# A change to a kernel

A Trainium2 kernel in raw Bass. Each change is traced through the code before it is run; then its result is given, and at the end why.

## The inputs

From the reference program:

~~~python
D_MODEL = 1024
BATCH = 1
SEQ = 512
DEPTH = 1
DEC_BATCH = 8
DEC_SEQ = 1
PAST_LEN = 256
PAGE_SIZE = 128
HEAD_DIM = 64
H_FOX = 8
H_NSA = 8
H_KV = 2
GQA_GROUP = H_NSA // H_KV
W_FOX = H_FOX * HEAD_DIM
W_NSA = H_NSA * HEAD_DIM
W_KV = H_KV * HEAD_DIM
D_FF = 2816
CMP_STRIDE = 16
CMP_LEN = 32
CMP_RATIO = CMP_LEN // CMP_STRIDE
CMP_HIDDEN = HEAD_DIM
SLC_LEN = 64
SLC_TOPN = 16
WINDOW = 512
ROPE_THETA = 10000.0
Q_BLOCK = 128
EPS = 1e-6
NEG = -1e30
FORCE_SCORE = 1e4
N_PAGES = PAST_LEN // PAGE_SIZE
N_POOL = (5 * DEC_BATCH * N_PAGES + 3) // 4
WIN_BUF = min(WINDOW, PAST_LEN)
IN_SPLITS = (W_FOX, W_FOX, W_FOX, H_FOX, W_NSA, 6 * W_KV, 3 * H_NSA)
IN_COLS = W_FOX * 3 + H_FOX + W_NSA + 6 * W_KV + 3 * H_NSA
kernel_name = 'hymba_fox_nsa_macaron_decode_step'
~~~

The reference program's inputs, by name, type and shape:

~~~text
x_prompt: float32 [1, 512, 1024]
x_sample: float32 [8, 1, 1024]
cache_fox_kv: float32 [1, 20, 128, 2, 8, 64]
cache_fox_logf: float32 [1, 20, 128, 8]
cache_nsa_kv: float32 [1, 20, 128, 4, 2, 64]
state_nsa_win_kv: float32 [1, 8, 256, 2, 2, 64]
page_table: int32 [8, 2]
g_ffn1_pre: float32 [1, 1024]
w_ffn1_gate: float32 [1, 1024, 2816]
w_ffn1_up: float32 [1, 1024, 2816]
w_ffn1_down: float32 [1, 2816, 1024]
g_ffn1_post: float32 [1, 1024]
g_mix_pre: float32 [1, 1024]
w_in: float32 [1, 1024, 2848]
b_fox_f: float32 [1, 8]
w_cmpk_1: float32 [1, 2048, 64]
w_cmpk_2: float32 [1, 64, 64]
pe_cmpk: float32 [1, 32, 64]
w_cmpv_1: float32 [1, 2048, 64]
w_cmpv_2: float32 [1, 64, 64]
pe_cmpv: float32 [1, 32, 64]
g_fox_out: float32 [1, 512]
g_nsa_out: float32 [1, 512]
w_out: float32 [1, 1024, 1024]
g_mix_post: float32 [1, 1024]
g_ffn2_pre: float32 [1, 1024]
w_ffn2_gate: float32 [1, 1024, 2816]
w_ffn2_up: float32 [1, 1024, 2816]
w_ffn2_down: float32 [1, 2816, 1024]
g_ffn2_post: float32 [1, 1024]
~~~

## The kernel

This version passes the check below. Parts that the changes do not touch are left out, as marked.

~~~python
from contextlib import ExitStack
import numpy as np
import concourse.bass as bass
from concourse import mybir
F32 = mybir.dt.float32
F32R = mybir.dt.float32r
BF16 = mybir.dt.bfloat16
I32 = mybir.dt.int32
ALU = mybir.AluOpType
ACT = mybir.ActivationFunctionType
AX = mybir.AxisListType
P = 128
D_MODEL, SEQ, DEC, PAST, PAGE = 1024, 512, 8, 256, 128
TOK = SEQ + DEC
HALF = TOK // 2
DH, HF, HN, HKV = 64, 8, 8, 2
D_FF = 2816
CMP_STRIDE, CMP_LEN = 16, 32
# ... lines 19 to 22 left out
SCALE = DH ** -0.5
# ... lines 24 to 30 left out
XLEN = SEQ + DEC * PAST + CMP_LEN
N_WIN = (XLEN - CMP_LEN) // CMP_STRIDE + 1
KCMP = NEWK + N_CMP_S
ROWS = DEC * HF
# ... lines 35 to 38 left out
BURST_AT = 60
TILES = (["fg"] + ["fq"] * 4 + ["fk"] * 4 + ["fv"] * 4
         + ["nq"] * 4 + ["cmpk", "slck", "wink", "cmpv", "slcv", "winv"])
NB1 = 13
NPROJ = len(TILES)
ROPED = ("nq", "cmpk", "slck", "wink")
AUXED = ROPED + ("fg", "fv", "slcv", "winv")
STACKED = ("fq", "nq", "fk", "slck", "wink")
# ... lines 47 to 58 left out
def const_columns():
    at, out = 0, {}
# ... lines 61 to 72 left out
def transfers():
    out, k = [], 0
    for f in (1, 2):
        part = []
        for kind, g, size, _, gates in ffn_phases():
# ... lines 78 to 85 left out
def of_kind(j, kinds):
    return sum(t in kinds for t in TILES[:j])
PAIRS = 48
PT_SLOTS = 8
def unit(v):
    if v < 4 * HF:
        return True, 2 * (v // 8) + v % 2, 0, v // 2 % 4, v // 8
    w = v - 4 * HF
    return False, 2 * (w // 16) + w % 2, w // 8 % 2, w // 2 % 4, 4 + w // 16
# ... lines 95 to 98 left out
        self.kind, self.g, self.size, before, gates = phase
# ... lines 100 to 114 left out
def layer_kernel(nc, I, O):
    with ExitStack() as ctx:
        made = {}
        def sem(name):
            if name not in made:
                made[name] = ctx.enter_context(nc.semaphore(name))
            return made[name]
# ... lines 122 to 136 left out
            def put(self, name, shape, dt):
                here = self.at
                size = int(np.prod(shape[1:])) * (2 if dt == BF16 else 4)
                self.at += -(-size // 32) * 32
                assert self.at <= self.end, (name, self.at, self.end)
                return nc.alloc_sbuf_tensor_at(name, shape, dt, offset=here)
# ... lines 143 to 149 left out
        identb = fixed.put("identb", [P, P], BF16)
        causalb = fixed.put("causalb", [P, P], BF16)
        selb = fixed.put("selb", [P, HF * P], BF16)
        cumb = fixed.put("cumb", [P, SEQ], BF16)
# ... lines 154 to 164 left out
        H = dense.put("H", [P, KT, TOK], F32)
        xh0 = dense.at
        XH = dense.put("XH", [P, KT, TOK], F32R)
        xl0 = dense.at
        XL = dense.put("XL", [P, KT, TOK], F32R)
        w_at = dense.at
# ... lines 171 to 182 left out
        SQ = ffn.put("SQ", [P, 2, TOK], F32)
        ACC = ffn.put("ACC", [P, TOK], F32)
# ... lines 185 to 193 stand in the diff
        PTS = att.put("PTS", [P, PT_SLOTS, QT, P], F32)
        t0 = att.at
        TR = att.put("TR", [P, 4, TOK], F32)
        r0 = att.at
        PR = att.put("PR", [P, 4, SEQ], F32)
        att.at = r0 + 4 * tile_b
        v_new = att.put("v_new", [DEC, 768], F32)
        HID = [att.put("HIDK", [P, N_WIN], F32), att.put("HIDV", [P, N_WIN], F32)]
        W2 = att.put("W2", [P, 2, P], F32)
        rope = Region(r0, 4 * tile_b)
        RO = rope.put("RO", [P, 2, TOK], F32)
# ... lines 205 to 208 left out
        cum_hi = fgr.put("cum_hi", [P, SEQ], BF16)
# ... lines 210 to 218 left out
        SCT = cs.put("SCT", [P, 2, SEQ], F32)
        SCM = cs.put("SCM", [P, QT, HN, 32], F32)
        PC = cs.put("PC", [P, QT, HN, 32], F32)
        PCT = cs.put("PCT", [P, 2, SEQ], F32)
# ... lines 223 to 229 stand in the diff
        cinv = cv.put("cinv", [P, QT, HN], F32)
        VF = [nc.alloc_sbuf_tensor_at("VF0", [P, 8, 512], F32, offset=xh0),
              nc.alloc_sbuf_tensor_at("VF1", [P, 8, 512], F32, offset=xl0)]
        dq = Region(q0, 32768)
        PZ = [None, None, dq.put("PZW", [P, NPG, DEC * ROWS], F32)]
        SC = [None, None, dq.put("SW", [ROWS, NEWK], F32)]
# ... lines 236 to 244 left out
        EN = dp.put("EN", [ROWS, HKV, DH], F32)
# ... lines 246 to 265 left out
        ps = ctx.enter_context(nc.psum_tensor("ps", [P, 8, 512], F32))
# ... lines 267 to 286 left out
        for d, (_, _, k, n) in enumerate(dmas):
            for j in range(n):
                where[k + j] = (d, j)
        D_F = (0, len(dmas) - FFN_STEPS)
        IT_F = (0, IT_F2)
        def item_width(k):
# ... lines 293 to 295 left out
            for kind, g, size, before, _ in ffn_phases():
# ... lines 297 to 304 left out
        def splitter(eng, part):
            def write(k, par, slot, count, j, width):
                if not isinstance(k, int) or k >= 2:
                    eng.wait_ge(used, k - 1)
                if part == "hi":
                    eng.wait_ge(w_raw[slot], count)
                    nc.scalar.copy(WH[:, par, 0:width], RAW[:, slot, j, 0:width]).then_inc(w_hi, 1)
                else:
                    eng.wait_ge(w_hi, k + 1)
                    nc.vector.tensor_tensor(WL[:, par, 0:width], RAW[:, slot, j, 0:width],
                                            WH[:, par, 0:width], ALU.subtract).then_inc(w_lo, 1)
# ... lines 316 to 327 left out
        def stored_sem(j):
            name, n = STORED[j]
            if name == "nsa" and n < 2:
                return f"nsa{n}_stored"
# ... lines 332 to 337 stand in the diff
        def scale_p(eng, tensor_scalar, u):
            fox, h, br, i, _ = unit(u)
            W = P * (i + 1)
            eng.wait_ge(sem("att_inv"), u + 1)
            c = 3 * h + 1 + br
# ... lines 343 to 348 stand in the diff
            return sum(scaled_by(v) == scaled_by(u) for v in range(u + 1))
        def turn_out(eng, copy, w, name):
            i = unit(w)[3]
# ... lines 352 to 354 left out
            copy(PTS[:, w % PT_SLOTS, 0:i + 1, :],
# ... lines 356 to 358 left out
        def _(sp):
# ... lines 360 to 363 left out
            def stream(first, count):
                for d in range(first, first + count):
# ... lines 366 to 372 left out
            def stream_ffn(f, skip):
                for phase in ffn_phases():
                    kind, g, size, before, _ = phase
                    first = D_F[f] + before
                    if not (skip and before == 0):
                        stream(first, 2)
                    name, idx, k, _ = dmas[first + 2]
                    width = I["w_" + name].shape[-1]
                    with sp.Fori(0, (size - 4) // 2) as i:
                        for j in (0, 1):
                            d = first + 2 + j
# ... lines 384 to 411 left out
            for n in (0, 1):
# ... lines 413 to 417 left out
                sp.dma_start(X[n][:, SEQ + DEC * PAST:XLEN], I["pe"][n]).then_inc(sem(f"cmp_in{n}"), 16)
                sp.wait_ge(sem(f"nsa{n}_stored"), 16)
                sp.dma_start(X[n][:, 0:SEQ], O["nsa"][n, :, 0:SEQ]).then_inc(sem(f"cmp_in{n}"), 16)
# ... lines 421 to 425 left out
            sp.wait_ge(sem("cmp_hid"), 1)
# ... lines 427 to 462 left out
        def _(act):
# ... lines 464 to 493 left out
            def ffn(f, s):
                def body(st):
# ... lines 496 to 510 left out
                    if st.kind == "gu":
                        act.wait_ge(sem("hid"), since("hid", f, st.gate + 1))
                        nc.scalar.copy(row(UH, st.m), HT[:, st.par, :]).then_inc(sem("hid_hi"), 1)
# ... lines 514 to 528 left out
            def stacks(j):
                kind = TILES[j]
                if kind not in STACKED:
                    return
# ... lines 533 to 548 stand in the diff
                if j in STORED:
                    name, n = STORED[j]
                    src = RO[:, of_kind(j, ROPED) % 2, :] if TILES[j] in ROPED else TR[:, j % 4, :]
                    act.dma_start(O[name][n], src).then_inc(sem(stored_sem(j)), 16)
            def late_part(j):
                kind = TILES[j]
                if kind in ROPED:
                    act.wait_ge(sem("roped"), of_kind(j, ROPED) + 1)
                    stacks(j)
                    store(j)
                elif kind in AUXED:
                    act.wait_ge(sem("turned"), of_kind(j, AUXED) + 1)
                    turned = ps[:, 4, :].rearrange("p (a n) -> p a n", a=QT)
                    if kind == "fg":
                        nc.scalar.activation(gates[:, :, :], turned[:, :, 0:24], ACT.Sigmoid)
                        act.wait_ge(sem("new_cleared"), 1)
                        nc.scalar.activation(fg_new[0:24, :], TR[0:24, 0, SEQ:TOK], ACT.Sigmoid).then_inc(
                            sem("turned_out"), 1)
                        return
                    c = 128 * of_kind(j, ("fv",)) if kind == "fv" else 128 * ("slcv", "winv").index(kind)
                    nc.scalar.copy(VT[:, :, c:c + P], turned)
                    n = c if kind == "fv" else 512 + c
                    nc.scalar.copy(v_new[:, n:n + P], ps[0:DEC, 5, 0:P]).then_inc(sem("turned_out"), 1)
# ... lines 572 to 578 left out
            def forget_out():
# ... lines 580 to 582 left out
                nc.scalar.copy(fg_new[32:40, :], LF[4][32:40, SEQ:TOK]).then_inc(sem("lf_new"), 1)
            def project(j0, j1):
                for j in range(j0, j1):
                    if j + 2 < NPROJ:
                        split(IT_PROJ + j + 2)
                    act.wait_ge(sem("projected"), j + 1)
                    kind = TILES[j]
                    if kind != "fg" and kind not in ROPED:
# ... lines 591 to 599 left out
            def pair_out(t):
                act.wait_ge(sem("att_pv"), pairs_until(t))
# ... lines 602 to 608 stand in the diff
                        if v >= 4:
                            act.wait_ge(sem("att_turned"), v - 3)
# ... lines 611 to 621 stand in the diff
                        pair_out(pairs.pop(0))
                for t in pairs:
                    pair_out(t)
            project(0, NB1)
            attention(0, 4 * HF, range(4))
            project(NB1, NPROJ)
            for n in (0, 1):
# ... lines 629 to 652 stand in the diff
                act.wait_ge(sem("cmp_back"), g + 1)
                nc.scalar.copy(PCT[:, g, :], ps[:, 6 + g, :]).then_inc(sem("cmp_pct"), 1)
            for n, (a, b) in enumerate(((0, NEWK), (0, NEWK), (0, NEWK), (NEWK, KCMP))):
                act.wait_ge(sem("d_max"), (1, 3, 4, 4)[n])
                dst = SC[n] if n < 3 else SC[1]
                src = SC[0][:, :] if n == 0 else ps[0:ROWS, 3 if n == 2 else 2, a:b]
                nc.scalar.activation(dst[:, a:b], src, ACT.Exp, bias=dmax[:, n:n + 1],
                                     accum_out=dsum[:, n:n + 1]).then_inc(sem("d_exp"), 1)
            for n in range(3):
                act.wait_ge(sem("d_turned"), n + 1)
                for g in range(NPG):
                    act.wait_ge(sem(f"pz_cleared{n}"), 1)
                    q = nc.scalar.copy(view(PZ[n][:, g, :], 0, [[ROWS + HF, DEC], [1, HF]]),
# ... lines 666 to 699 left out
        def _(dve):
# ... lines 701 to 706 left out
            def low(s, name, t):
                dve.wait_ge(sem("xhi"), since("xhi", s, t + 1))
                src = OT if s == "o" else H
                nc.vector.scalar_tensor_tensor(out=XL[:, t, :], in0=src[:, t, :], scalar=gain(name, t),
                                               in1=XH[:, t, :], op0=ALU.mult, op1=ALU.subtract).then_inc(
# ... lines 712 to 718 left out
            def after(s, name):
                dve.wait_ge(sem("yrstd"), since("yrstd", s, 1))
                for t in range(KT + 2):
                    if t < KT:
# ... lines 723 to 725 left out
                        nc.vector.tensor_tensor(UT[:, t % 2, :], Y[:, t, :], GT[:, 0, :], ALU.mult).then_inc(
# ... lines 727 to 735 left out
            def ffn(f, s):
                def body(st):
                    k = st.M * 2 + IT_F[f]
                    if st.kind == "gu":
                        dve.wait_ge(used, k + 1)
                        nc.vector.tensor_tensor(two(GT[:, st.par, :]), halves(0), two(R1[:, :]),
                                                ALU.mult).then_inc(sem("evac"), 1)
                        split_behind(f, st, 0)
                        dve.wait_ge(used, k + 2)
                        nc.vector.tensor_tensor(two(UT[:, st.par, :]), halves(1), two(R1[:, :]),
                                                ALU.mult).then_inc(sem("evac"), 1)
# ... lines 747 to 751 left out
                        nc.vector.tensor_tensor(HT[:, st.par, :], ST[:, st.par, :], UT[:, st.par, :],
                                                ALU.mult).then_inc(sem("hid"), 1)
# ... lines 754 to 771 left out
            def rope_part(j):
                r = of_kind(j, ROPED)
                dve.wait_ge(sem("turned"), of_kind(j, AUXED) + 1)
                if r >= 1:
                    dve.wait_ge(sem("roped"), r)
                nc.vector.tensor_tensor(two(RS[:, :]), halves(3), two(sin), ALU.mult).then_inc(
                    sem("rope_sin"), 1)
                dve.wait_ge(sem("rope_sin"), r + 1)
                dve.wait_ge(sem("rope_cos"), r + 1)
# ... lines 781 to 807 stand in the diff
                bias = gains[r, KT * len(GAINS):KT * len(GAINS) + 1]
                link(nc.vector.tensor_scalar(LF[0][r, :], TR[r, 0, :], bias, None, ALU.add))
                nc.vector.scalar_tensor_tensor(out=LF[1][r, :], in0=LF[0][r, :], scalar=-1.0, in1=LF[0][r, :],
                                               op0=ALU.mult, op1=ALU.max).then_inc(sem("lf_abs"), 1)
            def forget_gates():
                r = slice(32, 32 + HF)
                dve.wait_ge(sem("lf_ln"), 1)
                nc.vector.scalar_tensor_tensor(out=LF[4][r, :], in0=LF[0][r, :], scalar=0.0, in1=LF[3][r, :],
                                               op0=ALU.min, op1=ALU.subtract).then_inc(sem("lf_done"), 1)
            def forget_sums(step):
                r = slice(32, 32 + HF)
                if step == 0:
                    dve.wait_ge(sem("lf_done"), 1)
                    link(nc.vector.tensor_tensor_scan(LF[1][r, 0:SEQ], view(ones[r, :], 0, [[0, SEQ]]),
                                                      LF[4][r, 0:SEQ], 0.0, ALU.mult, ALU.add))
                elif step == 1:
                    link(nc.vector.tensor_copy(cum_hi[r, :], LF[1][r, 0:SEQ]))
                    dve.wait_ge(sem("new_cleared"), 1)
                    nc.vector.tensor_copy(cumb[0:HF, :], LF[1][r, 0:SEQ])
                elif step == 2:
                    link(nc.vector.tensor_tensor(LF[2][r, 0:SEQ], LF[1][r, 0:SEQ], cum_hi[r, :], ALU.subtract))
                    link(nc.vector.tensor_copy(cumb[r, :], LF[2][r, 0:SEQ]))
                else:
                    link(nc.vector.tensor_tensor(LF[3][r, 0:SEQ], LF[2][r, 0:SEQ], cumb[r, :], ALU.subtract))
                    nc.vector.tensor_copy(cumb[64:64 + HF, :], LF[3][r, 0:SEQ]).then_inc(sem("cum_ready"), 1)
            def cast_constants():
                dve.wait_ge(sem("late_in"), 16)
                nc.vector.tensor_copy(identb[:, :], ident)
                nc.vector.tensor_copy(causalb[:, :], late[:, 0:P])
                nc.vector.tensor_copy(selb[:, :], late[:, P:P + HF * P]).then_inc(sem("bf_ready"), 1)
            def project(j0, j1):
                for j in range(j0, j1 + 1):
                    if j < j1:
                        dve.wait_ge(used, IT_PROJ + j + 1)
                        if j >= 4:
# ... lines 843 to 848 stand in the diff
                                dve.wait_ge(sem("turned_out"), 1)
                        nc.vector.tensor_tensor(two(TR[:, j % 4, :]), halves(j % 2), two(R1[:, :]),
                                                ALU.mult).then_inc(sem("projected"), 1)
                    if j > j0 and TILES[j - 1] in ROPED:
                        rope_part(j - 1)
                    if j < min(j1, NPROJ - 2):
                        split(IT_PROJ + j + 2)
                    if j < j1:
                        dve.wait_ge(sem("projected"), j + 1)
                        if TILES[j] not in ROPED:
# ... lines 859 to 865 left out
                        elif j == 7:
                            cast_constants()
# ... lines 868 to 874 stand in the diff
                        nc.vector.reduce_max(row_max[:, v:v + 1], ps[:, score_bank(v), 0:W], AX.X,
                                             negate=True).then_inc(sem("att_max"), 1)
                    u = v - 1
                    if u0 <= u < u1:
                        dve.wait_ge(sem("att_exp"), u + 1)
                        nc.vector.reciprocal(row_inv[:, u:u + 1], row_sum[:, u:u + 1]).then_inc(
                            sem("att_inv"), 1)
                        if unit(u)[3] >= DVE_SCALES:
                            scale_p(dve, nc.vector.tensor_scalar, u)
                    if v == BURST_AT:
                        dve.wait_ge(sem("cmp_hid"), 1)
# ... lines 886 to 892 stand in the diff
            dve.wait_ge(sem("lf_stored"), 16)
            dve.wait_ge(sem("lf_new"), 1)
            attention(0, 4 * HF)
            project(NB1, NPROJ)
            dve.wait_ge(sem("turned_out"), of_kind(NPROJ, ("fg", "fv", "slcv", "winv")))
            attention(4 * HF, 96)
            dve.wait_ge(sem("qb_cleared"), 1)
            for h in range(HF):
                part = slice(64 * (h % 2), 64 * (h % 2) + 64)
                kv = slice(64 * (h // 4), 64 * (h // 4) + 64)
                nc.vector.tensor_copy(view(QBF[part, h // 2, :], h, [[ROWS + HF, DEC]]), fq_new[part, h // 2, :])
                q = nc.vector.tensor_copy(view(QBN[kv, :], h, [[ROWS + HF, DEC]]), nq_new[part, h // 2, :])
# ... lines 905 to 917 stand in the diff
                q = nc.vector.tensor_copy(VCZ[32 * (h % 4):32 * (h % 4) + 32, h // 2,
                                              64 * (h % 2):64 * (h % 2) + 64],
# ... lines 920 to 929 left out
            nc.vector.tensor_tensor(SCM[:, :, :, :], SCM[:, :, :, :], by_row(cmax), ALU.subtract).then_inc(
# ... lines 931 to 934 left out
            link(nc.vector.tensor_tensor(cinv[:, :, :], view(gates[:, :, :], 0, [[24, QT], [3, HN]]),
                                         csum[:, :, :], ALU.mult))
            link(nc.vector.tensor_tensor(PC[:, :, :, :], PC[:, :, :, :], by_row(cinv), ALU.mult))
            nc.vector.tensor_tensor(PC[:, :, :, :], PC[:, :, :, :], by_tile("cok"), ALU.mult).then_inc(
# ... lines 939 to 942 left out
            for t in range(4):
                dve.wait_ge(sem("cmp_pv"), t + 1)
                dve.wait_ge(sem("att_out"), 8)
                nc.vector.tensor_tensor(OT[:, 4 + t, 0:SEQ], OT[:, 4 + t, 0:SEQ], ps[:, 1 + t, :],
# ... lines 947 to 953 left out
            link(nc.vector.tensor_tensor(GB[:, :, :], view(ps[0:ROWS, 1, :], 0, [[DEC, 4], [1, DEC]]),
                                         view(const("is_b")[0:ROWS, :], 0, [[0, 4], [1, DEC]]), ALU.mult))
# ... lines 956 to 963 left out
            for n, bank, a, b in ((1, 2, 0, NEWK), (3, 2, NEWK, KCMP), (2, 3, 0, NEWK)):
                dve.wait_ge(sem("d_scored"), bank - 1)
                nc.vector.reduce_max(dmax[:, n:n + 1], ps[0:ROWS, bank, a:b], AX.X, negate=True).then_inc(
                    sem("d_max"), 1)
            for n, (buf, a, b) in enumerate(((0, 0, NEWK), (1, 0, NEWK), (2, 0, NEWK), (1, NEWK, KCMP))):
# ... lines 969 to 972 left out
                nc.vector.tensor_scalar(SC[buf][:, a:b], SC[buf][:, a:b], dinv[:, n:n + 1], gate,
                                        ALU.mult, **times).then_inc(sem("d_p"), 1)
# ... lines 975 to 979 left out
            nc.vector.tensor_tensor(PCX[:, :, 0:N_CMP_S],
                                    view(SC[1][:, NEWK:KCMP], 0, [[0, DEC], [1, N_CMP_S]]),
                                    view(const("is_b")[0:ROWS, :], 0, [[1, DEC], [0, N_CMP_S]]),
                                    ALU.mult).then_inc(sem("d_pn"), 1)
# ... lines 984 to 1010 left out
            for t in range(9):
                if t < 8:
                    dve.wait_ge(sem("orstd"), t // 4 + 1)
                    nc.vector.tensor_tensor(OT[:, t, :], OT[:, t, :], OR[:, t // 4, :], ALU.mult).then_inc(
# ... lines 1015 to 1026 left out
        def _(pool):
            nc.gpsimd.memset(fg_new[:, :], 0.0)
            nc.gpsimd.memset(cumb[:, :], 0.0).then_inc(sem("new_cleared"), 1)
# ... lines 1030 to 1039 left out
            def ffn(f, s):
                def body(st):
                    if st.kind == "gu":
                        pool.wait_ge(sem("hid_hi"), since("hid_hi", f, st.gate + 1))
                        nc.gpsimd.tensor_tensor(row(UL, st.m), HT[:, st.par, :], row(UH, st.m),
                                                ALU.subtract).then_inc(sem("hid_lo"), 1)
# ... lines 1046 to 1048 left out
            def project(j0, j1):
                for j in range(j0, j1):
                    if TILES[j] in ROPED:
                        r = of_kind(j, ROPED)
                        pool.wait_ge(sem("projected"), j + 1)
                        if r >= 1:
                            pool.wait_ge(sem("roped"), r)
                        nc.gpsimd.tensor_tensor(RC[:, :], TR[:, j % 4, :], cos, ALU.mult).then_inc(
                            sem("rope_cos"), 1)
            def attention(u0, u1):
                for u in range(u0, u1):
                    if unit(u)[3] < DVE_SCALES:
# ... lines 1061 to 1063 left out
            project(NB1, NPROJ)
            pool.wait_ge(used, IT_OUT)
            nc.gpsimd.memset(QBF[:, :, :], 0.0)
# ... lines 1067 to 1073 stand in the diff
            nc.gpsimd.memset(PZ[2][:, :, :], 0.0).then_inc(sem("pz_cleared2"), 1)
            pool.wait_ge(sem("cmp_pv"), 4)
            nc.gpsimd.memset(PZ[1][:, :, :], 0.0).then_inc(sem("pz_cleared1"), 1)
# ... lines 1077 to 1080 left out
        def _(pe):
# ... lines 1082 to 1084 left out
            def products(par, n, xh, xl, slot, first=True, last=True, kt0=0, arrived=None):
                for kt in range(n):
                    if arrived:
                        arrived(kt)
                    cols = slice(kt * P, kt * P + P)
                    for p, (w, x) in enumerate(((WH, xh), (WH, xl), (WL, xh))):
                        for half in (0, 1):
                            q = nc.tensor.matmul(ps[:, 2 * slot + half, 0:HALF], w[:, par, cols],
                                                 x[:, kt0 + kt, half * HALF:(half + 1) * HALF],
                                                 start=first and kt == 0 and p == 0,
                                                 stop=last and kt == n - 1 and p == 2)
                q.then_inc(used, 1)
            def all_partitions(src, slot, start=True, stop=True):
                for half in (0, 1):
                    q = nc.tensor.matmul(ps[:, 2 * slot + half, 0:HALF], ones,
                                         src[:, half * HALF:(half + 1) * HALF], start=start, stop=stop)
                return q
            def keep_warm(count, bank=7):
                for _ in range(count):
                    nc.tensor.matmul(ps[:, bank, :], cumb[:, 0:P], cumb[:, :], start=True, stop=True)
# ... lines 1105 to 1121 left out
            def ffn(f, before, s):
                def body(st):
                    k = st.M * 2 + IT_F[f]
                    known = st.number
                    if st.kind == "gu":
                        first = known == 0 and st.g == 0
# ... lines 1128 to 1144 left out
                    for e in (0, 1):
# ... lines 1146 to 1149 left out
                        products((IT_F[f] + e) % 2, n, UH, UL, st.par, first=e == 0, last=e == 1, kt0=e * n,
# ... lines 1151 to 1157 left out
            def turn(j):
                kind = TILES[j]
                if kind not in AUXED:
                    return
                src = TR[:, j % 4, :]
                pe.wait_ge(sem("projected"), j + 1)
                if kind in ROPED:
                    if of_kind(j, ROPED):
                        pe.wait_ge(sem("rope_sin"), of_kind(j, ROPED))
                    for half in (0, 1):
                        q = nc.tensor.matmul(ps[:, 6 + half, 0:HALF], const("rot"),
                                             src[:, half * HALF:(half + 1) * HALF], start=True, stop=True)
                    q.then_inc(sem("turned"), 1)
                    return
                n = of_kind(j, ("fg", "fv", "slcv", "winv"))
                if n:
                    pe.wait_ge(sem("turned_out"), n)
                if kind != "fg":
                    nc.tensor.transpose(ps[0:DEC, 5, 0:P], src[:, SEQ:TOK], ident)
                for i in range(QT):
                    q = nc.tensor.transpose(ps[:, 4, i * P:i * P + P], src[:, i * P:i * P + P], ident)
                q.then_inc(sem("turned"), 1)
            def project(j0, j1):
                for j in range(j0, j1):
# ... lines 1182 to 1185 left out
                    products((IT_PROJ + j) % 2, KT, XH, XL, j % 2, arrived=arrived)
                    if j > j0:
# ... lines 1188 to 1208 stand in the diff
                if w >= 2:
                    pe.wait_ge(sem("att_odd_out" if w % 2 else "att_even_out"), w // 2)
                for kb in range(i + 1):
                    q = nc.tensor.transpose(ps[:, 4 + w % 2, kb * P:kb * P + P],
                                            PR[:, w % 4, kb * P:kb * P + P], ident)
                q.then_inc(sem("att_turned"), 1)
            def weigh(n):
                pe.wait_ge(sem("att_even_out"), n + 1)
                pe.wait_ge(sem("att_odd_out"), n + 1)
                fox, _, br, i, t = unit(2 * n)
                first = br == 0 and i == 0
                if first and t >= 2:
                    pe.wait_ge(sem("att_out"), t - 1)
                for kb in range(i + 1):
                    for j in (0, 1):
                        h = unit(2 * n + j)[1]
                        c = h * DH if fox else br * P + (h // 4) * DH
                        q = nc.tensor.matmul(ps[64 * j:64 * j + 64, 6 + t % 2, i * P:i * P + P], VT[:, kb, c:c + DH],
                                             PTS[:, (2 * n + j) % PT_SLOTS, kb, :], start=first and kb == 0,
                                             stop=i == QT - 1 and kb == i and (fox or br == 1),
                                             skip_group_check=True)
                q.then_inc(sem("att_pv"), 1)
# ... lines 1231 to 1237 stand in the diff
                        r, c = slice(64 * kv, 64 * kv + 64), slice(64 * n, 64 * n + 64)
                        q = nc.tensor.matmul(ps[c, 4 + kv, 0:N_WIN], W1[n][r, j, r],
                                             view(X[n][r, :], j, [[CMP_STRIDE, N_WIN]]),
# ... lines 1241 to 1260 stand in the diff
            pe.wait_ge(sem("bf_ready"), 1)
            attention(0, 4 * HF)
# ... lines 1263 to 1269 stand in the diff
            pe.wait_ge(sem("w2_in"), 16)
            pe.wait_ge(sem("cmp_gelu"), 1)
            nc.tensor.matmul(ps[:, 0, 0:N_WIN - 1], W2[:, 0, :], HID[0][:, 0:N_WIN - 1],
                             start=True, stop=True).then_inc(sem("cmp_kv"), 1)
            pe.wait_ge(sem("cmp_gelu"), 2)
            nc.tensor.matmul(ps[0:32, 1, 0:P], HID[1][:, 0:32], W2[:, 1, :],
# ... lines 1276 to 1292 stand in the diff
                    q = nc.tensor.transpose(ps[:, 4 + i // 2, (i % 2) * 256 + g * P:(i % 2) * 256 + g * P + P],
                                            SCT[:, g, i * P:i * P + P], ident)
# ... lines 1295 to 1407 left out
        for part in range(3):
# ... lines 1409 to 1419 left out
def lay_out(x):
# ... lines 1421 to 1434 left out
    for f in (1, 2):
# ... lines 1436 to 1438 left out
        for g, size in enumerate(GROUPS):
            part = items(down[r:r + size * P])
# ... lines 1441 to 1443 left out
    fox = 3 * HF * DH
    nq = fox + HF
    kv = nq + HN * DH
# ... lines 1447 to 1478 left out
def kernel(**inputs):
# ... lines 1480 to 1490 left out
    fox = got["fox"].reshape(2, HF, DH, TOK).transpose(3, 0, 1, 2)
# ... lines 1492 to 1494 left out
    old = got["win_old"].reshape(DEC, PAST, 2, HKV, DH)
# ... lines 1496 to 1503 left out
~~~

## The check

Each version is built for the chip and then run in the instruction-level simulator with its race detector on. The run must end, and the outputs must be finite and agree with the reference within bounds. A version can fail by a data race, a semaphore race, a deadlock, NaN or inf, wrong values, a read of memory that it has not written, or a refusal by the build. The simulator fills memory that was never written with NaN and refuses most reads of bytes that still belong to an earlier tile.

## Change 1, to the kernel above

~~~diff
--- before.py
+++ after.py
@@ -185,9 +185,11 @@
         att = Region(a0, asize)
         OT = att.put("OT", [P, 8, TOK], F32)
         q0 = att.at
-        QST = att.put("QST", [P, 8, 2, SEQ], F32R)
+        QX = att.put("QX", [P, 8, SEQ], F32)
+        q_free = att.at
+        att.at = q0 + 32768
         k0 = att.at
-        KST = att.put("KST", [P, 8, SEQ], F32R)
+        KX = att.put("KX", [P, 8, SEQ], F32)
         v0 = att.at
         VT = att.put("VT", [P, QT, 512], F32)
         p0 = att.at
@@ -223,7 +225,7 @@
         cv = Region(v0, 8192)
         kc_new = cv.put("kc_new", [P, P], F32)
         vc_new = cv.put("vc_new", [P, P], F32)
-        KCS = cv.put("KCS", [P, 2, P], F32R)
+        KC = cv.put("KC", [P, HKV, 32], F32)
         VCZ = cv.put("VCZ", [P, 4, P], F32)
         cmax = cv.put("cmax", [P, QT, HN], F32)
         csum = cv.put("csum", [P, QT, HN], F32)
@@ -332,6 +334,8 @@
             return f"r_stored{of_kind(j, ROPED) % 2}" if TILES[j] in ROPED else f"t_stored{j % 4}"
         def stored_count(j):
             return 16 * (1 + sum(stored_sem(i) == stored_sem(j) for i in STORED if i < j))
+        def nsa_keys(kind, g):
+            return 4 + 2 * ("slck", "wink").index(kind) + g
         POST = {"a": "ffn1_post", "b": "mix_post", "c": "ffn2_post"}
         def score_bank(v):
             return v % 4
@@ -343,6 +347,8 @@
             gate, times = (None, {}) if fox else (gates[:, i, c:c + 1], {"op1": ALU.mult})
             tensor_scalar(PR[:, u % 4, 0:W], PR[:, u % 4, 0:W], row_inv[:, u:u + 1], gate, ALU.mult,
                           **times).then_inc(sem(scaled_by(u)), 1)
+        def cmp_bank(h):
+            return 2 * (h // 4) + h % 2
         def scaled_by(u):
             return "att_scaled_dve" if unit(u)[3] >= DVE_SCALES else "att_scaled_pool"
         def scaled_count(u):
@@ -533,16 +539,16 @@
                 t = j - TILES.index(kind)
                 src = RO[:, of_kind(j, ROPED) % 2, :] if kind in ROPED else TR[:, j % 4, :]
                 if kind in ("fq", "nq"):
-                    for h in range(2):
-                        for half in range(2):
-                            nc.scalar.mul(QST[64 * half:64 * half + 64, 2 * t + h, 0, :],
-                                          src[64 * h:64 * h + 64, 0:SEQ], SCALE)
+                    nc.scalar.mul(QX[:, t if kind == "fq" else 4 + t, :], src[:, 0:SEQ], SCALE)
                     new = fq_new if kind == "fq" else nq_new
                     nc.scalar.mul(new[:, t, :], src[:, SEQ:TOK], SCALE).then_inc(sem("stack_hi"), 1)
                     return
-                first = 2 * t if kind == "fk" else 2 * ("slck", "wink").index(kind)
-                for h in range(2):
-                    nc.scalar.copy(KST[64 * h:64 * h + 64, first + h, :], src[64 * h:64 * h + 64, 0:SEQ])
+                if kind == "fk":
+                    nc.scalar.copy(KX[:, t, :], src[:, 0:SEQ])
+                else:
+                    for g in range(HKV):
+                        part = slice(64 * g, 64 * g + 64)
+                        nc.scalar.copy(KX[part, nsa_keys(kind, g), :], src[part, 0:SEQ])
                 new = fk_new[:, t, :] if kind == "fk" else nk_new[:, ("slck", "wink").index(kind), :]
                 nc.scalar.copy(new, src[:, SEQ:TOK]).then_inc(sem("stack_hi"), 1)
             def store(j):
@@ -602,7 +608,11 @@
                 nc.scalar.copy(OT[:, t, 0:SEQ], ps[:, 6 + t % 2, :]).then_inc(sem("att_out"), 1)
             def attention(u0, u1, pairs):
                 pairs = list(pairs)
-                for v in range(u0, u1 + 3):
+                for v in range(u0, u1 + 4):
+                    if v == BURST_AT:
+                        act.wait_ge(sem("cmp_hid"), 1)
+                        nc.scalar.copy(HID[0][0:64, :], ps[0:64, 4, 0:N_WIN])
+                        nc.scalar.copy(HID[0][64:128, :], ps[0:64, 5, 0:N_WIN]).then_inc(sem("hid_k_out"), 1)
                     if v < u1:
                         W = P * (unit(v)[3] + 1)
                         act.wait_ge(sem("att_max"), v + 1)
@@ -611,11 +621,7 @@
                         nc.scalar.activation(PR[:, v % 4, 0:W], ps[:, score_bank(v), 0:W], ACT.Exp,
                                              bias=row_max[:, v:v + 1], accum_out=row_sum[:, v:v + 1]).then_inc(
                             sem("att_exp"), 1)
-                    if v == BURST_AT:
-                        act.wait_ge(sem("cmp_hid"), 1)
-                        nc.scalar.copy(HID[0][0:64, :], ps[0:64, 4, 0:N_WIN])
-                        nc.scalar.copy(HID[0][64:128, :], ps[0:64, 5, 0:N_WIN]).then_inc(sem("hid_k_out"), 1)
-                    w = v - 3
+                    w = v - 4
                     if w >= u0 and w % 2:
                         turn_out(act, nc.scalar.copy, w, "att_odd_out")
                     if pairs and w > 2 * pairs_until(pairs[0]) + 2:
@@ -629,24 +635,23 @@
                 act.wait_ge(sem(f"r_stored{n}"), max(stored_count(j) for j in STORED
                                                      if stored_sem(j) == f"r_stored{n}"))
             act.wait_ge(sem("nsa0_stored"), 16)
-            act.wait_ge(sem("stack_lo"), of_kind(NPROJ, STACKED))
+            act.wait_ge(sem("stack_lo"), 2)
             attention(4 * HF, 96, range(4, 8))
             for n in (0, 1):
                 act.wait_ge(sem(("hid_k_out", "hid_v_out")[n]), 1)
                 nc.scalar.activation(HID[n][:, 0:N_WIN - 1], HID[n][:, 0:N_WIN - 1], ACT.Gelu_apprx_tanh,
                                      bias=HID[n][:, N_WIN - 1:N_WIN]).then_inc(sem("cmp_gelu"), 1)
             act.wait_ge(sem("cmp_kv"), 1)
-            act.wait_ge(sem("kc_cleared"), 1)
             for kv in range(HKV):
-                nc.scalar.copy(KCS[64 * kv:64 * kv + 64, kv, 0:32],
-                               ps[64 * kv:64 * kv + 64, 0, 0:32]).then_inc(sem("kc_hi"), 1)
+                part = slice(64 * kv, 64 * kv + 64)
+                nc.scalar.copy(KC[part, kv, :], ps[part, 0, 0:32]).then_inc(sem("kc_same"), 1)
             nc.scalar.copy(kc_new[:, :], ps[:, 0, 32:160]).then_inc(sem("kc_new"), 1)
             act.wait_ge(sem("cmp_kv"), 3)
             nc.scalar.copy(vc_new[:, :], ps[:, 2, 0:P]).then_inc(sem("vc_new"), 1)
             for h in range(HN):
                 act.wait_ge(sem("cmp_scored"), h + 1)
                 nc.scalar.copy(SCT[32 * (h % 4):32 * (h % 4) + 32, h // 4, :],
-                               ps[0:32, h % 4, :]).then_inc(sem("cmp_sct"), 1)
+                               ps[32 * (h % 4):32 * (h % 4) + 32, cmp_bank(h), :]).then_inc(sem("cmp_sct"), 1)
             act.wait_ge(sem("cmp_shift"), 1)
             nc.scalar.activation(PC[:, :, :, :], SCM[:, :, :, :], ACT.Exp).then_inc(sem("cmp_exp"), 1)
             for g in (0, 1):
@@ -781,27 +786,19 @@
                 before = [i for i in STORED if TILES[i] in ROPED and of_kind(i, ROPED) == r - 2]
                 for i in before:
                     dve.wait_ge(sem(stored_sem(i)), stored_count(i))
+                for i in range(NPROJ):
+                    if TILES[i] in ROPED and TILES[i] in STACKED and of_kind(i, ROPED) == r - 2:
+                        dve.wait_ge(sem("stack_hi"), of_kind(i, STACKED) + 1)
                 nc.vector.tensor_tensor(RO[:, r % 2, :], RC[:, :], RS[:, :], ALU.add).then_inc(sem("roped"), 1)
             def stacks(j):
                 kind = TILES[j]
-                if kind not in STACKED:
+                if kind not in ("slck", "wink"):
                     return
-                t = j - TILES.index(kind)
-                src = RO[:, of_kind(j, ROPED) % 2, :] if kind in ROPED else TR[:, j % 4, :]
-                dve.wait_ge(sem("stack_hi"), of_kind(j, STACKED) + 1)
-                if kind in ROPED:
-                    dve.wait_ge(sem("roped"), of_kind(j, ROPED) + 1)
-                for h in range(2):
-                    part = slice(64 * h, 64 * h + 64)
-                    if kind in ("fq", "nq"):
-                        for half in range(2):
-                            q = nc.vector.scalar_tensor_tensor(
-                                out=QST[64 * half:64 * half + 64, 2 * t + h, 1, :], in0=src[part, 0:SEQ],
-                                scalar=SCALE, in1=QST[part, 2 * t + h, 0, :], op0=ALU.mult, op1=ALU.subtract)
-                    else:
-                        n = (2 * t if kind == "fk" else 2 * ("slck", "wink").index(kind)) + h
-                        q = nc.vector.tensor_tensor(KST[64 - 64 * h:128 - 64 * h, n, :], src[part, 0:SEQ],
-                                                    KST[part, n, :], ALU.subtract)
+                src = RO[:, of_kind(j, ROPED) % 2, :]
+                dve.wait_ge(sem("roped"), of_kind(j, ROPED) + 1)
+                for g in range(HKV):
+                    q = nc.vector.tensor_copy(KX[64 - 64 * g:128 - 64 * g, nsa_keys(kind, g), :],
+                                              src[64 * g:64 * g + 64, 0:SEQ])
                 q.then_inc(sem("stack_lo"), 1)
             def forget_arguments():
                 r = slice(32, 32 + HF)
@@ -843,6 +840,8 @@
                             old = j - 4
                             if old in STORED and TILES[old] not in ROPED:
                                 dve.wait_ge(sem(stored_sem(old)), stored_count(old))
+                            if TILES[old] in STACKED and TILES[old] not in ROPED:
+                                dve.wait_ge(sem("stack_hi"), of_kind(old, STACKED) + 1)
                             if TILES[old] in AUXED:
                                 dve.wait_ge(sem("turned"), of_kind(old, AUXED) + 1)
                             if TILES[old] == "fg":
@@ -868,7 +867,7 @@
                     if j > j0 and TILES[j - 1] in ROPED:
                         stacks(j - 1)
             def attention(u0, u1):
-                for v in range(u0, u1 + 3):
+                for v in range(u0, u1 + 4):
                     if v < u1:
                         W = P * (unit(v)[3] + 1)
                         dve.wait_ge(sem("att_scored"), v + 1)
@@ -886,7 +885,7 @@
                         nc.vector.tensor_copy(HID[1][64:128, :], ps[64:128, 5, 0:N_WIN])
                         nc.vector.tensor_copy(HID[1][0:64, :], ps[64:128, 4, 0:N_WIN]).then_inc(
                             sem("hid_v_out"), 1)
-                    w = v - 3
+                    w = v - 4
                     if w >= u0 and w % 2 == 0:
                         turn_out(dve, nc.vector.tensor_copy, w, "att_even_out")
             project(0, NB1)
@@ -905,13 +904,11 @@
             q.then_inc(sem("qb_filled"), 1)
             for b in range(KF_SLOTS):
                 nc.vector.tensor_copy(KF[:, b, :, PAST], fk_new[:, :, b]).then_inc(sem("kf_new"), 1)
-            dve.wait_ge(sem("kc_hi"), HKV)
+            dve.wait_ge(sem("kc_same"), HKV)
             dve.wait_ge(sem("kc_new"), 1)
             for kv in range(HKV):
-                nc.vector.tensor_tensor(KCS[64 - 64 * kv:128 - 64 * kv, kv, 0:32],
-                                        ps[64 * kv:64 * kv + 64, 0, 0:32],
-                                        KCS[64 * kv:64 * kv + 64, kv, 0:32], ALU.subtract).then_inc(
-                    sem("kc_lo"), 1)
+                nc.vector.tensor_copy(KC[64 - 64 * kv:128 - 64 * kv, kv, :],
+                                      ps[64 * kv:64 * kv + 64, 0, 0:32]).then_inc(sem("kc_other"), 1)
             dve.wait_ge(sem("cmp_kv"), 2)
             dve.wait_ge(sem("vc_cleared"), 1)
             for h in range(HN):
@@ -1067,7 +1064,6 @@
             nc.gpsimd.memset(QBN[:, :], 0.0).then_inc(sem("qb_cleared"), 1)
             attention(4 * HF, 96)
             pool.wait_ge(sem("att_pv"), PAIRS)
-            nc.gpsimd.memset(KCS[:, :, :].bitcast(F32), 0.0).then_inc(sem("kc_cleared"), 1)
             nc.gpsimd.memset(VCZ[:, :, :], 0.0).then_inc(sem("vc_cleared"), 1)
             nc.gpsimd.memset(PZ[0][:, :, :], 0.0).then_inc(sem("pz_cleared0"), 1)
             pool.wait_ge(sem("cmp_scored"), HN)
@@ -1188,21 +1184,22 @@
                         turn(j - 1)
                 turn(j1 - 1)
             def scores(v):
-                fox, h, br, i, _ = unit(v)
+                fox, _, br, i, _ = unit(v)
                 W = P * (i + 1)
-                n = max(W, 2 * P)
-                k = h if fox else 2 * br + h // 4
                 if v >= 4:
-                    pe.wait_ge(sem("att_exp"), v - 3)
-                bank = ps[:, score_bank(v), :]
-                for part in (0, 1):
-                    nc.tensor.matmul(bank[:, 0:n], QST[:, h, part, i * P:i * P + P], KST[:, k, 0:n],
-                                     start=part == 0, stop=False, skip_group_check=True)
-                if fox:
-                    nc.tensor.matmul(bank[:, 0:W], selb[:, h * P:h * P + P], cumb[:, 0:W],
-                                     start=False, stop=False, skip_group_check=True)
-                nc.tensor.matmul(bank[:, W - P:W], identb[:, :], causalb[:, :], start=False, stop=True,
-                                 skip_group_check=True).then_inc(sem("att_scored"), 1)
+                    pe.wait_ge(sem("att_exp"), v - 2)
+                for j in (0, 1):
+                    h, part = unit(v + j)[1], slice(64 * j, 64 * j + 64)
+                    q, k = (h // 2, h // 2) if fox else (4 + h // 2, 4 + 2 * br + h // 4)
+                    nc.tensor.matmul(ps[:, score_bank(v + j), 0:W], QX[part, q, i * P:i * P + P], KX[part, k, 0:W],
+                                     start=True, stop=False, skip_group_check=True)
+                for j in (0, 1):
+                    h, bank = unit(v + j)[1], ps[:, score_bank(v + j), :]
+                    if fox:
+                        nc.tensor.matmul(bank[:, 0:W], selb[:, h * P:h * P + P], cumb[:, 0:W],
+                                         start=False, stop=False, skip_group_check=True)
+                    nc.tensor.matmul(bank[:, W - P:W], identb[:, :], causalb[:, :], start=False, stop=True,
+                                     skip_group_check=True).then_inc(sem("att_scored"), 1)
             def turn_p(w):
                 i = unit(w)[3]
                 pe.wait_ge(sem(scaled_by(w)), scaled_count(w))
@@ -1231,7 +1228,7 @@
             def windows():
                 for n in (0, 1):
                     pe.wait_ge(sem(f"cmp_in{n}"), 16 * (3 + NPAGE))
-                pe.wait_ge(sem("att_even_out"), (BURST_AT - 4) // 2 + 1)
+                pe.wait_ge(sem("att_even_out"), (BURST_AT - 4) // 2)
                 pe.wait_ge(sem("att_odd_out"), (BURST_AT - 4) // 2)
                 for j in range(CMP_LEN):
                     for kv, n in ((0, 0), (1, 1), (0, 1), (1, 0)):
@@ -1241,20 +1238,21 @@
                                              start=j == 0, stop=j == CMP_LEN - 1, skip_group_check=True)
                 q.then_inc(sem("cmp_hid"), 1)
             def attention(u0, u1):
-                for v in range(u0, u1 + 3):
+                for v in range(u0, u1 + 4, 2):
                     if v < u1:
                         scores(v)
                     if v == BURST_AT:
                         windows()
                         pe.wait_ge(sem("hid_k_out"), 1)
                         pe.wait_ge(sem("hid_v_out"), 1)
-                    if v - 3 >= u0:
+                    if v - 4 >= u0:
+                        turn_p(v - 4)
                         turn_p(v - 3)
-                    if v % 2 == 0 and v - 6 >= u0:
+                    if v - 6 >= u0:
                         weigh((v - 6) // 2)
                 weigh(u1 // 2 - 1)
             project(0, NB1)
-            pe.wait_ge(sem("stack_lo"), of_kind(NB1, STACKED))
+            pe.wait_ge(sem("stack_hi"), of_kind(NB1, STACKED))
             pe.wait_ge(sem("projected"), NB1)
             pe.wait_ge(sem("turned_out"), of_kind(NB1, ("fg", "fv", "slcv", "winv")))
             pe.wait_ge(sem("cum_ready"), 1)
@@ -1263,7 +1261,8 @@
             pe.wait_ge(sem("att_out"), 4)
             pe.wait_ge(sem("att_even_out"), 2 * HF)
             project(NB1, NPROJ)
-            pe.wait_ge(sem("stack_lo"), of_kind(NPROJ, STACKED))
+            pe.wait_ge(sem("stack_hi"), of_kind(NPROJ, STACKED))
+            pe.wait_ge(sem("stack_lo"), 2)
             pe.wait_ge(sem("projected"), NPROJ)
             pe.wait_ge(sem("turned_out"), of_kind(NPROJ, ("fg", "fv", "slcv", "winv")))
             attention(4 * HF, 96)
@@ -1276,17 +1275,16 @@
                              start=True, stop=True).then_inc(sem("cmp_kv"), 1)
             nc.tensor.matmul(ps[:, 2, 0:P], HID[1][:, 32:160], W2[:, 1, :],
                              start=True, stop=True).then_inc(sem("cmp_kv"), 1)
-            pe.wait_ge(sem("kc_lo"), 2)
+            pe.wait_ge(sem("kc_same"), HKV)
+            pe.wait_ge(sem("kc_other"), HKV)
             pe.wait_ge(sem("kc_new"), 1)
             pe.wait_ge(sem("vc_placed"), 1)
             pe.wait_ge(sem("vc_new"), 1)
             for h in range(HN):
-                if h >= 4:
-                    pe.wait_ge(sem("cmp_sct"), h - 3)
-                for part in (0, 1):
-                    q = nc.tensor.matmul(ps[:, h % 4, :], KCS[:, h // 4, :], QST[:, h, part, :],
-                                         start=part == 0, stop=part == 1)
-                q.then_inc(sem("cmp_scored"), 1)
+                part = slice(64 * (h % 2), 64 * (h % 2) + 64)
+                nc.tensor.matmul(ps[32 * (h % 4):32 * (h % 4) + 32, cmp_bank(h), :], KC[part, h // 4, :],
+                                 QX[part, 4 + h // 2, :], start=True, stop=True,
+                                 skip_group_check=True).then_inc(sem("cmp_scored"), 1)
             pe.wait_ge(sem("cmp_sct"), HN)
             for i in range(QT):
                 for g in (0, 1):
~~~

### Trace

1. Hunks in order.
   - SBUF layout: `QST` [P,8,2,SEQ] F32R becomes `QX` [P,8,SEQ] F32, with `att.at = q0 + 32768`. `KST` becomes `KX` F32, same size.
   - cv region: `KCS` [P,2,P] becomes `KC` [P,HKV,32].
   - Helpers `nsa_keys` and `cmp_bank` are added.
   - ACT `stacks`: one scaled `QX` row block per fq/nq tile; `KX` from fk, slck, wink; `stack_hi`.
   - ACT attention: lag 3 becomes 4, and the `HID[0]` copies move ahead of exp.
   - ACT later: `stack_lo` 2, `KC`, `kc_same`, and `SCT` read from new banks and partitions.
   - DVE: waits on `stack_hi` before rewriting `RO` and `TR`; `stacks` only for slck/wink; lag 4; `kc_other`.
   - Pool: the `KCS` memset and `kc_cleared` go.
   - PE: paired scores, loop step 2, `windows` count, new entry waits, compressed scores in packed tiles.

2. Layout. `QST` took 8·2·512·4 = 32768 bytes; `QX` takes 16384, and `att.at` is restored to q0+32768, so k0 and all later offsets stand. `KX` is 16384 as before. In cv, `KCS` took 1024 bytes and `KC` takes 256, so the 8192 limit is not approached. Closed.

3. Head indices. For v=0, fox: h=0 and h=1, q=k=0, partitions 0:64 and 64:128. `QX[:, t, :]` and `KX[:, t, :]` hold head 2t below and 2t+1 above, which matches. For v=32: w=0, h=0,1, br=0, q=4, k=4. For v=88: w=56, h=6,7, br=56//8%2=1, i=0, q=7, k=4+2+1=7, equal to `nsa_keys("wink",1)`. v even makes h even for j=0, and i and br are shared by the pair (w//2, w//8). Is `KX[:,7]` written on both halves? ACT writes 64:128 from `src[64:128]`; DVE writes `64 - 64 * g:128 - 64 * g`, that is 0:64, from the same source. Both are waited for by `stack_hi` 14 (4+4+4+1+1) and `stack_lo` 2.

4. Score accumulation. The two K=64 matmuls sit in different row tiles. The Trainium skill (the PSUM page) forbids different row tiles in one bank at once; here banks are v%4 and (v+1)%4, so they differ. The later matmuls of bank v use all 128 rows, and the TensorE page has matmuls start and complete in program order. `start=True` covers 0:W, and both accumulating matmuls lie inside 0:W. Operands within each matmul share a dtype, F32 or BF16. Closed.

5. Score banks. `pe.wait_ge(sem("att_exp"), v - 2)`: at v=4, count 2 means exps 0 and 1 are done, freeing banks 0 and 1 for units 4 and 5. At v=94, count 92 covers 90 and 91. Each exp waited for `att_max`, so DVE's read is over too.

6. Does the step-2 loop deadlock? PE at v issues scores v, v+1, then turns v-4, v-3, then weigh (v-6)/2.
   - exp(v) waits `att_turned` v-3, which turn v-4 in the same PE trip gives; exp(v+1) needs turn v-3, likewise. Scores at v need exp(v-3), which needs turn v-7, done two trips earlier.
   - turn v-4 needs the even output of v-6, made in DVE trip v-2. turn v-3 needs the odd output of v-5, made in ACT trip v-1 after exp(v-1); that needs turn v-5 from PE trip v-2.
   - weigh needs outputs v-6 and v-5: the same two.
   First call: v runs 0..34, the last turns are 30 and 31, weigh(14), then weigh(15) after the loop. ACT and DVE run to v=35, so w reaches 31 and 30. The second call ends at v=98 with turns 94 and 95. No cycle appears.

7. PR slots. exp(v) overwrites `PR[v % 4]` after `att_turned` ≥ v-3, so transpose v-4 has read it. That transpose itself waits for the scaling of v-4. Closed. The leading lines of `turn_out` that guard `PTS` are left out; PE weighs n at v=2n+6, while slot 2n is next needed at w=2n+8, v=2n+12, so its order is not reversed by the longer lag.

8. Burst at 60. PE has turned up to 55; evens 0..54 are 28 outputs and odds 1..55 are 28. `(BURST_AT - 4) // 2` = 28 for both, so banks 4 and 5 are free. DVE gives even 54 in trip 58, ACT gives odd 55 in trip 59, both before they wait for `cmp_hid`. Could DVE trip 60 stall? It needs score 60, issued before `windows`, and exp(59), in ACT trip 59. ACT copies before exp(60), so PE's `hid_k_out` is met. ACT reads partitions 0:64 of bank 4 while DVE reads 64:128: different quadrants, which the PSUM page allows.

9. `TR` and `RO` reuse. DVE no longer reads fq/fk, so ACT's read of `TR[j % 4]` needs its own guard: at j=5, old=1 (fq0), `stack_hi` 1; at j=12, old=8 (fk3), `stack_hi` 8. These are present. For `RO`, r=2 waits for nq0, count 9; r=5 waits for nq3, count 12; r=6 has r-2 = cmpk, which is not stacked and keeps its store wait. ACT does nq0's late part from `roped` 1, which does not depend on r=2. The `stack_hi` increments come from ACT alone, in tile order. Closed.

10. `PR` over `RO`. `PR` starts at r0, as does `rope`. ACT's exp in the second call is ordered after its own `RO` reads by PE's wait for `stack_hi` 14, followed by `att_scored` and `att_max`; DVE's copies are covered by `stack_lo` 2, whose last increment is after wink, the last roped tile. `RC` and `RS` were consumed before that `roped`.

11. `KC` over `VT`. The wait on `kc_cleared`, which came after `att_pv` 48, is gone. May ACT overwrite `VT` while PE reads it? ACT ran `for t in pairs: pair_out(t)`, waiting for `pairs_until(7)`, and then `cmp_kv` 1, a matmul behind all weighs in PE order. Either wait orders it. DVE writes after `kc_same`. All 128 partitions of both kv slots get 32 columns: own half by ACT, other half by DVE, so no byte is unwritten. DVE reads bank 0 after `kc_new`, so ACT has left that bank.

12. Compressed scores. `cmp_bank` for h=0..7 is 0,1,0,1,2,3,2,3; output partitions 0,32,64,96 twice: eight disjoint areas, so dropping `cmp_sct, h - 3` is sound. Row tile follows h%2, and banks 0 and 2 get only even h while 1 and 3 get only odd, so no bank meets two row tiles. ACT copying `ps[0:32, 0]` while PE writes `ps[64:96, 0]` is different quadrants. Prior readers: bank 0 by `kc_new`, `kc_same`, `kc_other`; bank 1 by `vc_placed`; bank 2 by `vc_new`; bank 3 by exp(95), earlier on ACT than `kc_same`. M=32 matches `SCT`'s 32 partitions, same start.

13. `QX` lifetime. Slots 4..7 are read by the compressed scores; Pool clears `PZ[2]` at q0 only after `cmp_scored` 8. The places of `PZ[0]` and cs are left out, so nothing is claimed of them beyond the unchanged offsets.

14. Weighing. No fault was met on the printed lines. The riskiest new access is ACT's unguarded-looking write of `KC` over `VT`, closed by `act.wait_ge(sem("cmp_kv"), 1)` after the last `pair_out`; next is the packed compressed scores, closed by the `cmp_bank` parity. The forecast is a pass, with some doubt left for hidden regions and guards.

Verdict before the run: it passes the check (chance of passing: 86 in 100).

### Result

The version passed the check. It also gave the right result on a Trainium2 chip.

## Why change 1 passed

A near version deadlocked:

~~~text
DeadlockException: Deadlock detected!
simulate(): machine quiescent with 21 timeline(s) still parked — deadlock:
  core 0 I-2174: parked on SemWait { wait: SyncWait { sync_type: semaphore, id: 171, ant_name: Some("att_turned"), wait_mode: sem_ge_imm, wait_value: Some(57), wait_reg: None }, receive_overhead_ns: 8 }
  core 0 I-4147: parked on SemWait { wait: SyncWait { sync_type: semaphore, id: 171, ant_name: Some("att_turned"), wait_mode: sem_ge_imm, wait_value: Some(57), wait_reg: None }, receive_overhead_ns: 11 }
[cut]
~~~

From that version to this one:

~~~diff
--- before.py
+++ after.py
@@ -610,4 +610,8 @@
                 pairs = list(pairs)
                 for v in range(u0, u1 + 4):
+                    if v == BURST_AT:
+                        act.wait_ge(sem("cmp_hid"), 1)
+                        nc.scalar.copy(HID[0][0:64, :], ps[0:64, 4, 0:N_WIN])
+                        nc.scalar.copy(HID[0][64:128, :], ps[0:64, 5, 0:N_WIN]).then_inc(sem("hid_k_out"), 1)
                     if v < u1:
                         W = P * (unit(v)[3] + 1)
@@ -618,8 +622,4 @@
                                              bias=row_max[:, v:v + 1], accum_out=row_sum[:, v:v + 1]).then_inc(
                             sem("att_exp"), 1)
-                    if v == BURST_AT:
-                        act.wait_ge(sem("cmp_hid"), 1)
-                        nc.scalar.copy(HID[0][0:64, :], ps[0:64, 4, 0:N_WIN])
-                        nc.scalar.copy(HID[0][64:128, :], ps[0:64, 5, 0:N_WIN]).then_inc(sem("hid_k_out"), 1)
                     w = v - 4
                     if w >= u0 and w % 2:
~~~

It could most easily have broken in the burst at `BURST_AT` = 60. The deciding rule is in the code: each engine meets its waits in program order. In trip 60 PE issues `scores(v)` and `windows()`, then waits for `hid_k_out` before `turn_p(v - 4)`. The previous trip, 58, turned 54 and 55, so `att_turned` stands at 56.

ACT's exp(60) waits for `att_turned` `v - 3` = 57, which only the turn of 56 gives. This version therefore has ACT copy `HID[0]` and increment `hid_k_out` above `if v < u1:`. `cmp_hid` needs nothing from exp(60), since `windows` asks for 28 even and 28 odd outputs, all made earlier.

The near version differs only in having that block below the exp. ACT then waits for the turn, and PE for ACT. The message shows two instructions parked on `att_turned` 57 while the machine is quiescent; likely one is ACT's exp(60) and the other DVE's `turn_out` of unit 56. PE's wait is not among the printed lines; the code puts it at `hid_k_out`.

The kernel before the change also had the block below the exp. Its lag of 3 with single steps protected it: PE turned 56 in trip 59, ahead of the burst.

The trace in hindsight. The forecast was right. Step 8 decided it: "ACT copies before exp(60), so PE's `hid_k_out` is met", with 28 and 28 outputs before the burst, as recounted. Step 6 traces the ordinary trips but leaves the burst to step 8. Step 14 ranks `KC` over `VT` as riskiest, although the near run hung at the burst. Step 11's `pairs_until`, step 12's `vc_placed` and step 7's `PTS` guards rest partly on left-out lines. The simulator pass finds no fault in those hidden guards or in the placing of `PZ[0]`; the correct chip run adds one observed result.

To carry over. When turns are paired and lagged by one more unit, take the trip where PE pauses for another engine's copy and check that this engine does not first wait for a turn that PE issues after the pause.
